# A change to a kernel

A Trainium2 kernel in raw Bass. Each change is traced through the code before it is run; then its result is given, and at the end why.

## The inputs

From the reference program:

~~~python
D_MODEL = 1024
BATCH = 1
SEQ = 2048
DEPTH = 1
DEC_BATCH = 1
DEC_SEQ = 32
PAST_LEN = 512
CHUNK = 64
PAST_CHUNKS = 8
ATT_WINDOW = PAST_CHUNKS * CHUNK
BAND = ATT_WINDOW + CHUNK
MIX_W = D_MODEL
ATT_W = MIX_W // 2
CONV_W = MIX_W - ATT_W
HEAD_DIM = 64
N_HEADS = ATT_W // HEAD_DIM
REL_CLIP = 128
N_REL = 2 * REL_CLIP + 1
CONV_WIDTH = 31
CONV_HIST = CONV_WIDTH - 1
D_FF = -(-8 * D_MODEL // (3 * 256)) * 256
PLE_DIM = 256
IN_COLS = 3 * ATT_W + 2 * CONV_W
EPS = 1e-6
NEG = -1e30
kernel_name = 'hybrid_chunk_attn_conformer_conv_step'
_drawn_inputs = setup_inputs
def setup_inputs(seed: int = 0) -> dict:
    key = jax.random.key(seed)
    ks = jax.random.split(key, 23)
    rows = min(ATT_WINDOW, PAST_LEN)
    def nrm(k, shape, scale):
        return jax.random.normal(k, shape, jnp.float32) * scale
    return {
        'x_prompt': nrm(ks[0], (BATCH, SEQ, D_MODEL), 1.0),
        'x_sample': nrm(ks[1], (DEC_BATCH, DEC_SEQ, D_MODEL), 1.0),
        'p_prompt': nrm(ks[2], (DEPTH, BATCH, SEQ, PLE_DIM), 1.0),
        'p_sample': nrm(ks[3], (DEPTH, DEC_BATCH, DEC_SEQ, PLE_DIM), 1.0),
        'cache_k': nrm(ks[4], (DEPTH, DEC_BATCH, rows, N_HEADS, HEAD_DIM), 1.0),
        'cache_v': nrm(ks[5], (DEPTH, DEC_BATCH, rows, N_HEADS, HEAD_DIM), 0.5),
        'state_conv': nrm(ks[6], (DEPTH, DEC_BATCH, CONV_HIST, CONV_W), 0.5),
        'g_mix': 1.0 + nrm(ks[7], (DEPTH, D_MODEL), 0.02),
        'w_in': nrm(ks[8], (DEPTH, D_MODEL, IN_COLS), D_MODEL ** -0.5),
        'q_gain': 1.0 + nrm(ks[9], (DEPTH, HEAD_DIM), 0.02),
        'k_gain': 1.0 + nrm(ks[10], (DEPTH, HEAD_DIM), 0.02),
        'rel_bias': nrm(ks[11], (DEPTH, N_HEADS, N_REL), 0.1),
        'conv_w': nrm(ks[12], (DEPTH, CONV_WIDTH, CONV_W), CONV_WIDTH ** -0.5),
        'conv_b': nrm(ks[13], (DEPTH, CONV_W), 0.01),
        'conv_ln_g': 1.0 + nrm(ks[14], (DEPTH, CONV_W), 0.02),
        'conv_ln_b': nrm(ks[15], (DEPTH, CONV_W), 0.01),
        'w_out': nrm(ks[16], (DEPTH, MIX_W, D_MODEL), MIX_W ** -0.5),
        'g_ffn': 1.0 + nrm(ks[17], (DEPTH, D_MODEL), 0.02),
        'w_gate_up': nrm(ks[18], (DEPTH, D_MODEL, 2 * D_FF), D_MODEL ** -0.5),
        'w_down': nrm(ks[19], (DEPTH, D_FF, D_MODEL), D_FF ** -0.5),
        'g_ple': 1.0 + nrm(ks[20], (DEPTH, D_MODEL), 0.02),
        'w_ple_gate': nrm(ks[21], (DEPTH, D_MODEL, D_MODEL), D_MODEL ** -0.5),
        'w_ple_proj': nrm(ks[22], (DEPTH, PLE_DIM, D_MODEL), PLE_DIM ** -0.5),
    }
def setup_inputs(seed=0):
    import zlib
    import numpy as np
    out = dict(_drawn_inputs(seed))
    spreads = {}
    factors = {'q_gain': 31.469,
     'rel_bias': 8.0,
     'conv_b': 7.398,
     'conv_ln_g': 6.148,
     'conv_ln_b': 25.997,
     'g_ffn': 4.444,
     'g_ple': 64.0}
    for name, (base, spread) in spreads.items():
        noise = np.random.default_rng([zlib.crc32(name.encode()), seed]).standard_normal(out[name].shape)
        drawn = base * np.exp(spread * noise) if base else spread * noise
        out[name] = __import__('jax').numpy.asarray(drawn.astype(out[name].dtype))
    for name, factor in factors.items():
        out[name] = (out[name] * factor).astype(out[name].dtype)
    return out
~~~

## The kernel

This version passes the check below. Parts that the changes do not touch are left out, as marked.

~~~python
from contextlib import ExitStack
import concourse.bass as bass
from concourse import mybir
F32 = mybir.dt.float32
F32R = mybir.dt.float32r
ACT = mybir.ActivationFunctionType
ALU = mybir.AluOpType
AX = mybir.AxisListType
P = 128
D = 1024
SEQ, DEC = 2048, 32
NT = SEQ + DEC
# ... lines 13 to 15 left out
AW = 512
CT = AW // P
HEADS, HD = 8, 64
CHUNK, PAST = 64, 512
TAPS, HIST = 31, 30
# ... lines 21 to 28 left out
V_GMIX, V_GFFN, V_GPLE, V_GQ, V_GK, V_CB, V_LG, V_LB, V_CW = 0, 8, 16, 24, 25, 26, 30, 34, 38
NVEC = V_CW + CT * TAPS
GPAD = HIST + SEQ + HIST + DEC
CW = 32
NCH = N // CW
# ... lines 34 to 36 left out
        def sb(name, shape, dt=F32, until=None):
            return (until or ctx).enter_context(nc.sbuf_tensor(name, shape, dt))
# ... lines 39 to 60 left out
def gw_load(sp, t, gw, w, ch, arrived):
    rows = t["o_g"].rearrange("(c p) n -> p c n", p=P)
    at = w * N + ch * CW if ch < NCH - 1 else w * N + ((w >> 2) * HIST + ch * CW)
    sp.dma_start(gw[:, :, ch, :], rows[:, :, bass.ds(at, HIST + CW)]).then_inc(arrived, 16)
def constants(nc, t, c, s):
    with ExitStack() as ctx:
        vec_in, raw_in, passed, cleared, filled, shaped, zeroed, high, low = (
# ... lines 68 to 73 left out
        rows = t["o_g"].rearrange("(c p) n -> p c n", p=P)
# ... lines 75 to 124 left out
def passes(nc, out, w, u, kts, first, last):
    mm = None
    for n, (kw, ku) in enumerate(kts):
        for j, (wp, up) in enumerate(((0, 0), (0, 1), (1, 0))):
            mm = nc.tensor.matmul(out, w[wp](kw), u[up](ku), start=first and n == 0 and j == 0,
                                  stop=last and n == len(kts) - 1 and j == 2)
    return mm
class WeightRing:
# ... lines 133 to 143 left out
    def high(self, act, v, pair, slot, kts):
        act.wait_ge(self.loaded[slot], pair * 16 + 16)
        act.wait_ge(self.used, v + 1)
        self.nc.scalar.activation(self.hi[:, slot, 0:kts, :], self.raw[:, slot, 0:kts, :],
                                  ACT.Copy).then_inc(self.hi_done, 1)
# ... lines 149 to 154 left out
def project(nc, t, c, s):
    NU = 20
    QK, VU, GU = 8, 8, 12
    FIN = 10
    with ExitStack() as ctx:
        def sb(name, shape, dt=F32):
            return ctx.enter_context(nc.sbuf_tensor("a_" + name, shape, dt))
        def ps(name, shape):
            return ctx.enter_context(nc.psum_tensor("a_" + name, shape, F32))
        def sem(name):
            return ctx.enter_context(nc.semaphore("a_" + name))
# ... lines 166 to 182 left out
        ps_rs = ps("ps_rs", [P, 512])
        ps_ss = ps("ps_ss", [P, 512])
        ps_bc = ps("ps_bc", [P, 2, 512])
        ps_vt = ps("ps_vt", [P, 2, 512])
        u_read = sem("u_read")
        x_in, x_hi, x_lo, x_sq, x_sum = sem("x_in"), sem("x_hi"), sem("x_lo"), sem("x_sq"), sem("x_sum")
        rs_mm, rs_sd, rs = sem("rs_mm"), sem("rs_sd"), sem("rs")
        z_out, z_sq = sem("z_out"), sem("z_sq")
        ss_mm, ss_sd, ss_r = sem("ss_mm"), sem("ss_sd"), sem("ss_r")
        bc_mm, zn_out, znh_out, znl_out = sem("bc_mm"), sem("zn_out"), sem("znh_out"), sem("znl_out")
        v_tr, v_out, vh_out, vl_out = sem("v_tr"), sem("v_out"), sem("vh_out"), sem("vl_out")
        sig_out, glu_out = sem("sig_out"), sem("glu_out")
        st_qk = [sem("st_q"), sem("st_k")]
        st_v = sem("st_v")
        st_glu = [sem("st_g0"), sem("st_g1")]
# ... lines 198 to 203 left out
        def _(sp):
# ... lines 205 to 210 left out
            sp.sem_inc(st_v, 48)
            for q in range(2):
                sp.sem_inc(st_qk[q], (32, 48)[q])
                sp.sem_inc(st_glu[q], 32)
            with sp.Fori(0, NB) as b:
                for i in range(NU):
# ... lines 217 to 223 left out
                    if FIN <= i < FIN + QK:
                        j = i - FIN
                        m, q = j // 2, j % 2
                        rows = slice(m * P, (m + 1) * P)
                        sp.wait_ge(znl_out, b * QK + (j + 1))
                        sp.dma_start(s["qk"[q] + "h"][rows, bass.ds(b * N, N)], znh[:, q, :].bitcast(F32)).then_inc(st_qk[q], 16)
                        sp.dma_start(s["qk"[q] + "l"][rows, bass.ds(b * N, N)], znl[:, q, :].bitcast(F32)).then_inc(st_qk[q], 16)
                        if q:
                            sp.dma_start(t["o_k"][rows, bass.ds(b * N, N)], zn[:, q, :]).then_inc(st_qk[q], 16)
                    if i == VU + CT:
                        sp.wait_ge(vl_out, b * CT + CT)
                        for dst, src in ((t["o_v"], vt[:, :, :]), (s["vh"], vh[:, :, :].bitcast(F32)),
                                         (s["vl"], vl[:, :, :].bitcast(F32))):
                            sp.dma_start(dst[bass.ds(b * N, N), :].rearrange("(g p) d -> p g d", p=TG),
                                         src).then_inc(st_v, 16)
                    if i > GU and i % 2:
                        m = (i - GU) // 2
                        sp.wait_ge(glu_out, b * CT + (m + 2))
                        rows, cut = slice(m * P, (m + 1) * P), N - DEC
                        sp.dma_start(t["o_g"][rows, bass.ds(b * N + HIST, cut)],
                                     glu[:, m % 2, 0:cut]).then_inc(st_glu[m % 2], 16)
                        sp.dma_start(t["o_g"][rows, bass.ds(b * N + (b >> 2) * HIST + (HIST + cut), DEC)],
                                     glu[:, m % 2, cut:N]).then_inc(st_glu[m % 2], 16)
# ... lines 247 to 253 left out
        def _(act):
# ... lines 255 to 257 left out
            def split_x(k):
                nc.scalar.activation(uh[:, k, :], x[:, k, :], ACT.Identity,
                                     scale=vec[:, V_GMIX + k:V_GMIX + k + 1]).then_inc(x_hi, 1)
            def sqrt_rs(n):
                act.wait_ge(rs_mm, n)
                nc.scalar.activation(sd[:, :], ps_rs[:, 0:N], ACT.Sqrt, scale=1.0 / D,
                                     bias=c["eps"][:, :]).then_inc(rs_sd, 1)
            ring.high(act, 0, 0, 0, KD)
# ... lines 266 to 268 left out
            ring.high(act, 1, 0, 1, KD)
            square_x(16)
            sqrt_rs(1)
            with act.Fori(0, NB) as b:
                for i in range(NU):
# ... lines 274 to 281 left out
                    ring.high(act, b * NU + (i + 2), b * (NU // 2) + (i + 2) // 2, i % 2, KD)
# ... lines 283 to 289 left out
                    if i == QK:
                        act.wait_ge(ss_mm, b * QK + QK)
                        nc.scalar.activation(sd16[:, :], ps_ss[0:16, 0:N], ACT.Sqrt, scale=1.0 / HD,
                                             bias=c["eps"][0:16, :]).then_inc(ss_sd, 1)
                        sqrt_rs(b + 2)
                    if VU < i <= VU + CT:
# ... lines 296 to 298 left out
                        nc.scalar.activation(vh[:, :, m * P:(m + 1) * P],
                                             ps_vt[0:TG, m % 2, :].rearrange("p (g d) -> p g d", g=NG),
                                             ACT.Copy).then_inc(vh_out, 1)
                    if FIN <= i < FIN + QK:
# ... lines 303 to 305 left out
                        nc.scalar.activation(znh[:, q, :], zn[:, q, :], ACT.Copy).then_inc(znh_out, 1)
# ... lines 307 to 318 left out
        def _(dve):
            def sum_x(n):
                dve.wait_ge(x_sq, n)
                nc.vector.tensor_reduce(out=ssum[:, :], in_=xsq[:, :, :].rearrange("p k n -> p n k"),
                                        axis=AX.X, op=ALU.add).then_inc(x_sum, 1)
            def split_x(n, k):
                dve.wait_ge(x_hi, n + (k + 1))
                nc.vector.scalar_tensor_tensor(ul[:, k, :], x[:, k, :], vec[:, V_GMIX + k:V_GMIX + k + 1],
                                               uh[:, k, :].bitcast(F32), ALU.mult, ALU.subtract).then_inc(x_lo, 1)
# ... lines 328 to 330 left out
            dve.sem_inc(z_out, 2)
            dve.sem_inc(glu_out, 1)
            with dve.Fori(0, NB) as b:
                for i in range(NU):
# ... lines 335 to 347 left out
                    dst = zqk[:, i, :] if i < QK else z[:, i % 2, :]
                    nc.vector.tensor_tensor(dst, acc[:, i % 2, 0:N], rstd[:, :], ALU.mult).then_inc(z_out, 1)
# ... lines 350 to 352 left out
                    if VU < i <= VU + CT:
                        m = i - 1 - VU
                        cols = slice(m * P, (m + 1) * P)
# ... lines 356 to 358 left out
                        nc.vector.tensor_tensor(vl[:, :, cols], tr, vh[:, :, cols].bitcast(F32),
                                                ALU.subtract).then_inc(vl_out, 1)
                    if FIN <= i < FIN + QK:
# ... lines 362 to 370 left out
                        nc.vector.tensor_tensor(znl[:, q, :], zn[:, q, :], znh[:, q, :].bitcast(F32),
                                                ALU.subtract).then_inc(znl_out, 1)
# ... lines 373 to 380 left out
        def _(pe):
            pe.sem_inc(ring.used, 2)
# ... lines 383 to 386 left out
            with pe.Fori(0, NB) as b:
                for i in range(NU):
# ... lines 389 to 392 left out
                    if i == 0:
                        for k in range(KD):
                            pe.wait_ge(x_lo, b * KD + (k + 1))
                            mm = passes(nc, acc[:, 0, 0:N], w, u, [(k, k)], k == 0, k == KD - 1)
                    elif i == NU - 1:
                        for k in range(KD):
                            mm = passes(nc, acc[:, i % 2, 0:N], w, u, [(k, k)], k == 0, k == KD - 1)
                            if k < KD - 1:
                                mm.then_inc(u_read, 1)
                    else:
                        mm = passes(nc, acc[:, i % 2, 0:N], w, u, [(k, k) for k in range(KD)], True, True)
                    mm.then_inc(ring.used, 1)
# ... lines 405 to 415 left out
                            pe.wait_ge(vl_out, b * CT + (m - 1))
                        for g in range(NG):
                            tr = nc.tensor.transpose(ps_vt[0:TG, m % 2, g * P:(g + 1) * P],
                                                     z[:, (i - 1) % 2, g * TG:(g + 1) * TG], c["ident"][:, :])
                        tr.then_inc(v_tr, 1)
                    if FIN <= i < FIN + QK:
                        j = i - FIN
                        pe.wait_ge(ss_r, b + 1)
                        if j >= 2:
                            pe.wait_ge(zn_out, b * QK + (j - 1))
                        nc.tensor.matmul(ps_bc[:, j % 2, 0:N], c["selT"][:, j, :], r16[:, :], start=True,
                                         stop=True).then_inc(bc_mm, 1)
def attend(nc, t, c, s):
    PQ, GT, WIN, PW = P, 6, 6 * P, 5 * P
    UG = 2 * HEADS
    HP = HEADS // 2
    with ExitStack() as ctx:
        def sb(name, shape, dt=F32):
            return ctx.enter_context(nc.sbuf_tensor("b_" + name, shape, dt))
        def ps(name, shape):
            return ctx.enter_context(nc.psum_tensor("b_" + name, shape, F32))
        def sem(name):
            return ctx.enter_context(nc.semaphore("b_" + name))
        bias = sb("bias", [P, HEADS, PW])
# ... lines 440 to 452 stand in the diff
        q_in = [sem(f"q_in{hp}") for hp in range(HP)]
        sc_turn, q_turn = sem("sc_turn"), sem("q_turn")
        qk_done, sc_done, ex_done, rinv_done, pn_done, tr_done = (sem(n) for n in (
# ... lines 456 to 462 stand in the diff
                    "bias0": (first - j) * P}
        FIRST = [{"g": g, "slot": g % 2, "pairs": [pair(j, 4 - 2 * g) for j in range(2)]} for g in range(2)]
        SAMPLE = {"g": 8, "slot": 0,
                  "pairs": [{"q0": 0, "j": 0, "mq": DEC, "tile0": 0, "keys": [P] * 4 + [DEC], "bias0": 0}]}
        def inner(it):
            return [{"g": it * 2 + (2 + k), "slot": k, "pairs": [pair(j, j) for j in range(2)]} for k in range(2)]
        def sections(eng, run):
            run(FIRST, 0, 0, 0)
            with eng.Fori(0, 3) as it:
                run(inner(it), it * (2 * UG) + 2 * UG, it * (2 * HP) + 2 * HP, it * 2 + 2)
            run([SAMPLE], 8 * UG, 8 * HP, 8)
        def units(groups):
# ... lines 475 to 480 stand in the diff
                return [(k, wd, 0, DEC) for k, wd in enumerate(ps_[0]["keys"])]
# ... lines 482 to 494 stand in the diff
            return d.rearrange("(c p) n -> p c n", p=P)
        block = ctx.enter_context(nc.Block())
        @block.sync
        def _(sp):
            def load_window(g):
                sl, at = g["slot"], g["g"]
                short = (2 - at) * 2 * PQ if isinstance(at, int) and at < 2 else 0
                k0 = at * (2 * PQ) - (PAST - short)
                for dst, src in ((kh, "kh"), (kl, "kl")):
                    sp.dma_start(dst[:, sl, :, short:WIN].bitcast(F32),
                                 rows(s[src])[:, :, bass.ds(k0, WIN - short)]).then_inc(win_in[sl], 16)
                for dst, src in ((vh, "vh"), (vl, "vl")):
                    sp.dma_start(dst[:, sl, short // P:GT, :].bitcast(F32),
                                 s[src][bass.ds(k0, WIN - short), :].rearrange("(t p) d -> p t d", p=P)).then_inc(win_in[sl], 16)
            def load_q(n, c0, width):
                for hp in range(HP):
                    if not (isinstance(n, int) and n == 0):
                        sp.wait_ge(qk_done, n * UG + 4 * (hp + 1) - UG)
                        sp.sem_inc(q_turn, 1)
                    for dst, src in ((qh, "qh"), (ql, "ql")):
# ... lines 515 to 523 stand in the diff
            ext = t["ext"]
            sp.dma_start(bias[:, :, :], bass.AP(ext.tensor, P - 1, [[EXT - 1, P], [P * EXT, HEADS], [1, PW]])).then_inc(bias_in, 16)
# ... lines 526 to 532 stand in the diff
                sp.wait_ge(pv_done, n * HP + HP)
            for k in range(2):
                group(k, False)
                load_window({"g": 2 + k, "slot": k})
            with sp.Fori(0, 2) as it:
                for k in range(2):
                    group(it * 2 + (2 + k), False)
                    load_window({"g": it * 2 + (4 + k), "slot": k})
            group(6, False)
            new = bass.ds(SEQ, DEC)
            for dst, name in ((kh, "kh"), (kl, "kl")):
                sp.dma_start(dst[:, 0, :, PAST:PAST + DEC].bitcast(F32), rows(s[name])[:, :, new]).then_inc(win_in[0], 16)
                sp.dma_start(dst[:, 0, :, 0:PAST].bitcast(F32),
                             s["c" + name].rearrange("p (c n) -> p c n", c=HP)).then_inc(win_in[0], 16)
            for dst, name in ((vh, "vh"), (vl, "vl")):
                sp.dma_start(dst[0:DEC, 0, 4, :].bitcast(F32), s[name][new, :]).then_inc(win_in[0], 16)
                sp.dma_start(dst[:, 0, 0:4, :].bitcast(F32),
# ... lines 550 to 556 stand in the diff
            pool.wait_ge(gw_in, 16 * NCH)
            n = 0
            for ct in range(CT):
                yc = y[:, ct, :].rearrange("p (a b) -> p a b", b=CW)
                w0 = V_CW + ct * TAPS
                nc.gpsimd.tensor_scalar(yc, gw[:, ct, :, 0:CW], vec[:, w0:w0 + 1],
                                        vec[:, V_CB + ct:V_CB + ct + 1], ALU.mult, ALU.add).then_inc(cv_step, 1)
            for k in range(1, TAPS):
                for ct in range(CT):
                    yc = y[:, ct, :].rearrange("p (a b) -> p a b", b=CW)
                    tc = tmp[:, :].rearrange("p (a b) -> p a b", b=CW)
                    wk = V_CW + ct * TAPS + k
                    pool.wait_ge(cv_step, CT + 2 * n)
                    nc.gpsimd.tensor_scalar(tc, gw[:, ct, :, k:k + CW], vec[:, wk:wk + 1], 0.0,
                                            ALU.mult, ALU.add).then_inc(cv_step, 1)
                    pool.wait_ge(cv_step, CT + 2 * n + 1)
                    nc.gpsimd.tensor_tensor(yc, yc, tc, ALU.add).then_inc(cv_step, 1)
                    n += 1
        @block.vector
        def _(dve):
            dve.wait_ge(bias_in, 16)
            nc.vector.memset(bias[0:CHUNK, :, PW - CHUNK:PW], NEG).then_inc(masked, 1)
            nc.vector.memset(bias[CHUNK:P, :, 0:CHUNK], NEG).then_inc(masked, 1)
# ... lines 580 to 606 stand in the diff
                                            ALU.mult).then_inc(pn_done, 1)
# ... lines 608 to 614 stand in the diff
                    u = us[last_of[k]]
                    wd = 2 * PQ if u["mq"] == P else DEC
# ... lines 617 to 638 stand in the diff
        def _(act):
# ... lines 640 to 649 stand in the diff
                def high(i):
                    u = us[i]
# ... lines 652 to 680 stand in the diff
        def _(pe):
            def run(groups, n0, k0, g0):
# ... lines 683 to 689 stand in the diff
                        got = 64 * 4 + 16 * 8 if mq != P else u["g"] * 32 + (64 - 32 * sl)
                        pe.wait_ge(win_in[sl], got)
                    if u["hh"] == 0 and u["j"] == 0:
# ... lines 693 to 712 stand in the diff
                    u = us[k * per]
                    todo = products(groups[u["group"]])
                    n = len(todo)
                    if part == 0:
                        pe.wait_ge(ptl_done, n0 + per * (k + 1))
                        if k >= 2:
                            pe.wait_ge(atl_done, k0 + (k - 1))
                    mm = None
                    for x in range(n * part // per, n * (part + 1) // per):
                        a, wd, q0, nq = todo[x]
                        for j, (pt, vt) in enumerate(((pth, vh), (ptl, vh), (pth, vl))):
                            mm = nc.tensor.matmul(ps_o[:, k % 2, :, q0:q0 + nq],
                                                  vt[0:wd, u["slot"], a, u["hp"] * P:(u["hp"] + 1) * P],
                                                  pt[0:wd, k % 2, a, :, q0:q0 + nq],
# ... lines 727 to 738 stand in the diff
                    values(us[-1]["quad"], part)
            sections(pe, run)
def finish(nc, t, c, s):
    OU, HF = 8, KF // 2
    HU = 2 * HF + KD
    GU = [OU, OU + HU]
    DU = [g + 2 * HF for g in GU]
    E0 = OU + 2 * HU
    NU = E0 + KD
    KE = KD + KP
    T0 = KF + KD
    NTAP = CT * TAPS
    with ExitStack() as ctx:
        def sb(name, shape, dt=F32):
            return ctx.enter_context(nc.sbuf_tensor("c_" + name, shape, dt))
        def ps(name, shape):
            return ctx.enter_context(nc.psum_tensor("c_" + name, shape, F32))
        def sem(name):
            return ctx.enter_context(nc.semaphore("c_" + name))
        ring = WeightRing(nc, ctx, "c_", HF)
        h = sb("h", [P, KD, N])
        mh, ml = (sb(n, [P, KD, N], F32R) for n in ("mh", "ml"))
        uh, ul = (sb(n, [P, KD, N], F32R) for n in ("uh", "ul"))
        hh, hl = (sb(n, [P, HF, N], F32R) for n in ("hh", "hl"))
        p = sb("p", [P, KP, N])
# ... lines 764 to 771 left out
        acc, acc_p = ps("acc", [P, 2, 512]), ps("acc_p", [P, 2, 512])
        ps_n, ps_c = ps("ps_n", [P, 512]), ps("ps_c", [P, 512])
        x_in = [sem(f"x_in{m}") for m in range(KD)]
        mix_in, p_in, p_hi, p_lo, gw_in = (sem(n) for n in ("mix_in", "p_in", "p_hi", "p_lo", "gw_in"))
        left = sem("left")
        u_hi, u_lo, sq_out, sum_out = (sem(n) for n in ("u_hi", "u_lo", "sq_out", "sum_out"))
        n_mm, n_sd, n_r = sem("n_mm"), sem("n_sd"), sem("n_r")
        sig_out, gs_out, hid_out, hid_hi, hid_lo = (sem(n) for n in (
            "sig_out", "gs_out", "hid_out", "hid_hi", "hid_lo"))
        e_out, y_out = sem("e_out"), sem("y_out")
        stored = [sem("stored0"), sem("stored1")]
        tap = sem("tap")
        cv_sum, cv_mm, cv_xc, cv_sq, cv_sd, cv_r, cv_xn, cv_aff, cv_out, cv_hi, cv_lo = (sem("cv_" + n) for n in (
            "sum", "mm", "xc", "sq", "sd", "r", "xn", "aff", "out", "hi", "lo"))
# ... lines 786 to 795 left out
        def weights(sp, u):
            kind, half, m = place(u)
            if kind == "out":
                src = t["w_out"][m * P:(m + 1) * P, :]
            elif kind == "gu":
                r = half * 2 * HF + m
                src = t["w_gu"][r * P:(r + 1) * P, :]
            elif kind == "down":
                src = t["w_down"][m * P:(m + 1) * P, half * HF * P:(half + 1) * HF * P]
            else:
                src = t["w_ple"][m * P:(m + 1) * P, :]
            ring.load(sp, src, u % 2, ktiles(u))
        def phases(eng, b, step, fstep, cut=0, peel=0, first=0):
            for u in range(OU):
                step(b, u)
            for half in range(2):
# ... lines 812 to 814 left out
                with eng.Fori(start, HF - cut // 2 - peel) as f:
# ... lines 816 to 818 left out
                for u in range(DU[half] - cut, DU[half] + KD):
# ... lines 820 to 823 left out
        def mix_load(sp, b):
            for dst, src in ((mh, "mh"), (ml, "ml")):
                sp.dma_start(dst[:, 0:CT, :].bitcast(F32),
                             s[src].rearrange("(k p) n -> p k n", p=P)[:, :, bass.ds(b * N, N)]).then_inc(mix_in, 16)
# ... lines 828 to 832 left out
        def _(sp):
# ... lines 834 to 842 left out
            for q in range(2):
                sp.sem_inc(stored[q], 16)
            def step(b, u):
                if u >= E0:
                    m = u - E0
                    sp.wait_ge(y_out, b * KD + (m + 1))
                    sp.dma_start(t["o_y"][bass.ds(b * P, P), m * N:(m + 1) * N], yo[:, m % 2, :]).then_inc(stored[m % 2], 16)
# ... lines 850 to 868 left out
            for q in range(2):
                sp.wait_ge(ring.loaded[q], 16 * (NU * NB // 2 + 2))
                sp.wait_ge(stored[q], 16 * (1 + NB * KD // 2))
# ... lines 872 to 876 left out
        def _(act):
            ring.high(act, 0, 0, 0, KD)
            ring.high(act, 1, 0, 1, KD)
            def tail(n, stage):
# ... lines 881 to 883 left out
                elif stage == "sd":
                    act.wait_ge(cv_mm, n * 2 + 2)
                    nc.scalar.activation(csd[:, :], ps_c[:, 0:N], ACT.Sqrt, scale=1.0 / AW, bias=c["eps"][:, :]).then_inc(cv_sd, 1)
                elif stage == "high":
                    act.wait_ge(cv_out, n + 1)
                    nc.scalar.activation(mh[:, CT:KD, :], cx[:, :, :], ACT.Copy).then_inc(cv_hi, 1)
                else:
                    act.wait_ge(cv_xn, n * CT + (stage + 1))
                    gain, off = (vec[:, v + stage:v + stage + 1] for v in (V_LG, V_LB))
                    nc.scalar.activation(cx[:, stage, :], y[:, stage, :], ACT.Identity, scale=gain, bias=off).then_inc(cv_aff, 1)
                    act.wait_ge(cv_aff, n * (2 * CT) + (2 * stage + 1))
                    nc.scalar.activation(y[:, stage, :], y[:, stage, :], ACT.Sigmoid, scale=gain, bias=off).then_inc(cv_aff, 1)
            def tile_out(b, u, n, m, gain):
                act.wait_ge(left, b * NU + (u + 3))
                nc.scalar.activation(uh[:, m, :], h[:, m, :], ACT.Identity,
                                     scale=vec[:, gain + m:gain + m + 1]).then_inc(u_hi, 1)
# ... lines 900 to 907 left out
            def norm(b, i):
                act.wait_ge(n_mm, b * 2 + (i + 1))
                nc.scalar.activation(sd[:, :], ps_n[:, 0:N], ACT.Sqrt, scale=1.0 / D, bias=c["eps"][:, :]).then_inc(n_sd, 1)
            def step(b, u):
                v = u + 2
                kind, half, m = place(u)
                ring.high(act, b * NU + v, b * (NU // 2) + v // 2, v % 2, ktiles(v % NU))
# ... lines 915 to 923 left out
                if u == 3:
                    act.wait_ge(p_in, b * 16 + 16)
                    nc.scalar.activation(ph[:, :, :], p[:, :, :], ACT.Copy).then_inc(p_hi, 1)
# ... lines 927 to 934 left out
                if u == E0 + 5:
                    tail(b + 1, "high")
            def fstep(b, half, f):
                n, kts = half * HF, ktiles(DU[half]) if isinstance(f, int) else KD
                ring.high(act, b * NU + f * 2 + (GU[half] + 2), b * (NU // 2) + f + (GU[half] // 2 + 1), 0, kts)
                act.wait_ge(left, b * NU + f * 2 + (GU[half] + 3))
                nc.scalar.activation(sig[:, :], g[:, :], ACT.Sigmoid).then_inc(sig_out, 1)
                ring.high(act, b * NU + f * 2 + (GU[half] + 3), b * (NU // 2) + f + (GU[half] // 2 + 1), 1, kts)
                act.wait_ge(hid_out, b * KF + f + (n + 1))
                nc.scalar.activation(hh[:, bass.ds(f, 1), :], hid[:, :].unsqueeze(1), ACT.Copy).then_inc(hid_hi, 1)
            for stage in ("square", "sd", 0, 1, 2, 3, "high"):
# ... lines 946 to 949 left out
        def _(pool):
# ... lines 951 to 954 left out
            def fstep(b, half, f):
                for j in range(2):
                    ring.low(pool, b * NU + f * 2 + (GU[half] + j + 2), j, ktiles(DU[half]) if isinstance(f, int) else KD)
# ... lines 958 to 960 left out
        def _(dve):
            dve.sem_inc(left, 2)
            dve.sem_inc(tap, 1)
            def tail(n, stage):
                if stage == "sum":
                    nc.vector.tensor_reduce(out=csum[:, :], in_=y[:, :, :].rearrange("p c n -> p n c"),
                                            axis=AX.X, op=ALU.add).then_inc(cv_sum, 1)
                elif stage == "center":
                    dve.wait_ge(cv_mm, n * 2 + 1)
                    for ct in range(CT):
                        nc.vector.scalar_tensor_tensor(y[:, ct, :], ps_c[:, 0:N], -1.0 / AW, y[:, ct, :],
                                                       ALU.mult, ALU.add).then_inc(cv_xc, 1)
                elif stage == "sum2":
                    dve.wait_ge(cv_sq, n + 1)
                    nc.vector.tensor_reduce(out=csum[:, :], in_=cx[:, :, :].rearrange("p c n -> p n c"),
                                            axis=AX.X, op=ALU.add).then_inc(cv_sum, 1)
                elif stage == "scale":
# ... lines 978 to 980 left out
                    for ct in range(CT):
                        nc.vector.tensor_tensor(y[:, ct, :], y[:, ct, :], crs[:, :], ALU.mult).then_inc(cv_xn, 1)
# ... lines 983 to 985 left out
                else:
                    dve.wait_ge(cv_hi, n + 1)
                    nc.vector.tensor_tensor(ml[:, CT:KD, :], cx[:, :, :], mh[:, CT:KD, :].bitcast(F32),
                                            ALU.subtract).then_inc(cv_lo, 1)
            def taps(b, k, n):
                for ct in range(CT):
                    yc = y[:, ct, :].rearrange("p (a b) -> p a b", b=CW)
                    dve.wait_ge(tap, b * NTAP + (n * CT + ct - CT + 2))
                    nc.vector.scalar_tensor_tensor(
                        yc, gw[:, ct, :, bass.ds(k, CW)], vec[:, bass.ds(k + (V_CW + ct * TAPS), 1)], yc,
# ... lines 996 to 1076 left out
        def _(pe):
# ... lines 1078 to 1080 left out
            U = [lambda k: uh[:, k, :], lambda k: ul[:, k, :]]
            M = [lambda k: mh[:, k, :], lambda k: ml[:, k, :]]
            H = [lambda k: hh[:, k, :], lambda k: hl[:, k, :]]
            E = [lambda k: ph[:, k, :], lambda k: pl[:, k, :]]
            ALL = [(k, k) for k in range(KD)]
# ... lines 1086 to 1088 left out
            def first_use(b, i, out, wq):
                pe.wait_ge(u_lo, b * (2 * KD) + (KD * (i + 1) - 2))
                passes(nc, out, wq, U, ALL[:KD - 2], True, False)
                for k in range(KD - 2, KD):
                    pe.wait_ge(u_lo, b * (2 * KD) + (KD * i + k + 1))
                    mm = passes(nc, out, wq, U, [(k, k)], False, k == KD - 1)
# ... lines 1095 to 1098 left out
            def step(b, u):
# ... lines 1100 to 1106 left out
                if u == 0:
                    passes(nc, out, w(q), M, ALL[:CT], True, False)
                    pe.wait_ge(cv_lo, b + 1)
                    mm = passes(nc, out, w(q), M, ALL[CT:], False, True)
                elif kind == "out":
                    mm = passes(nc, out, w(q), M, ALL, True, True)
                elif kind == "down":
                    if m == 0:
# ... lines 1115 to 1117 left out
                        mm = passes(nc, out, w(q), H, [(HF - 1, HF - 1)], False, True)
                    else:
                        mm = passes(nc, out, w(q), H, [(k, k) for k in range(HF)], True, True)
                else:
# ... lines 1122 to 1126 left out
                    mm = first_use(b, 1, out, w(q)) if m == 0 else passes(nc, out, w(q), U, ALL, True, True)
# ... lines 1128 to 1134 left out
            def fstep(b, half, f):
                for j in range(2):
                    pe.wait_ge(ring.lo_done, b * NU + f * 2 + (GU[half] + j + 1))
                    pe.wait_ge(left, b * NU + f * 2 + (GU[half] + j + 1))
                    if isinstance(f, int) and half == j == 0:
                        mm = first_use(b, 0, acc[:, j, 0:N], w(j))
                    else:
                        mm = passes(nc, acc[:, j, 0:N], w(j), U, ALL, True, True)
# ... lines 1143 to 1149 left out
def kernel(x_prompt, x_sample, p_prompt, p_sample, cache_k, cache_v, state_conv, g_mix, w_in, q_gain, k_gain,
# ... lines 1151 to 1168 left out
    part = [wi[AW * i:AW * (i + 1)] for i in range(5)]
# ... lines 1170 to 1209 left out
~~~

## The check

Each version is built for the chip and then run in the instruction-level simulator with its race detector on. The run must end, and the outputs must be finite and agree with the reference within bounds. A version can fail by a data race, a semaphore race, a deadlock, NaN or inf, wrong values, a read of memory that it has not written, or a refusal by the build. The simulator fills memory that was never written with NaN and refuses most reads of bytes that still belong to an earlier tile.

## Change 1, to the kernel above

~~~diff
--- before.py
+++ after.py
@@ -440,13 +440,12 @@
         qh, ql = (sb(n, [P, HP, 2 * PQ], F32R) for n in ("qh", "ql"))
         kh, kl = (sb(n, [P, 2, HP, WIN], F32R) for n in ("kh", "kl"))
         vh, vl = (sb(n, [P, 2, GT, AW], F32R) for n in ("vh", "vl"))
-        pr = sb("pr", [P, 2, PW])
-        nmx, rsum, rinv = sb("nmx", [P, 2]), sb("rsum", [P, 2]), sb("rinv", [P, 2])
+        pr = sb("pr", [P, 3, PW])
+        nmx, rsum, rinv = sb("nmx", [P, 3]), sb("rsum", [P, 3]), sb("rinv", [P, 3])
         pth, ptl = (sb(n, [P, 2, GT, 2, 2 * PQ], F32R) for n in ("pth", "ptl"))
-        ath, atl = (sb(n, [P, HP, 2 * PQ], F32R) for n in ("ath", "atl"))
+        ath, atl = (sb(n, [P, 2, 2 * PQ], F32R) for n in ("ath", "atl"))
         tmp = sb("tmp", [P, N])
-        ps_s = ps("ps_s", [P, 2, 2, 512])
-        ps_t = ps("ps_t", [P, 1024])
+        ps_s, ps_t = ps("ps_s", [P, 3 * 512]), ps("ps_t", [P, 3 * 512])
         ps_o = ps("ps_o", [P, 2, 2, 2 * PQ])
         bias_in, masked, gw_in = sem("bias_in"), sem("masked"), sem("gw_in")
         win_in = [sem("win_in0"), sem("win_in1")]
@@ -456,7 +455,7 @@
             "qk_done", "sc_done", "ex_done", "rinv_done", "pn_done", "tr_done"))
         pth_done, ptl_done, pv_done, ath_done, atl_done = (sem(n) for n in (
             "pth_done", "ptl_done", "pv_done", "ath_done", "atl_done"))
-        stored = sem("stored")
+        stored = [sem("stored0"), sem("stored1")]
         cv_step = sem("cv_step")
         def pair(j, first):
             return {"q0": j * PQ, "j": j, "mq": PQ, "tile0": first, "keys": [P] * (j + 5 - first),
@@ -475,6 +474,9 @@
             return [{**p, "slot": g["slot"], "hp": hp, "hh": hh, "g": g["g"], "group": k, "w": sum(p["keys"]),
                      "quad": k * HP + hp}
                     for k, g in enumerate(groups) for hp in range(HP) for p in g["pairs"] for hh in range(2)]
+        def out_at(us, i):
+            per = 4 if us[0]["mq"] == P else 2
+            return i // per - 1 + 1 if i % per == per - 1 and i // per >= 1 else 0
         def products(g):
             ps_ = g["pairs"]
             if len(ps_) == 1:
@@ -482,13 +484,17 @@
             lo, lo1 = ps_[0]["tile0"], ps_[1]["tile0"]
             whole = [(a, P, 0, 2 * PQ) for a in range(lo1, 5)]
             return whole + [(a, P, 0, PQ) for a in range(lo, lo1)] + [(5, P, PQ, PQ)]
-        def pieces(u):
+        def banks(i, keys):
+            base, cut = (i % 2) * PW, 512 * (i % 2 + 1)
+            return [(base, min(cut, base + keys))] + ([(cut, base + keys)] if base + keys > cut else [])
+        def pieces(i, u):
             mq, full, q0, a = u["mq"], sum(k == P for k in u["keys"]), u["q0"], u["tile0"]
-            flat = ps_t[:, 0:full * P].rearrange("p (t q) -> p t q", q=P)[:, :, 0:mq]
+            base = (i % 2) * PW
+            flat = ps_t[:, base:base + full * P].rearrange("p (t q) -> p t q", q=P)[:, :, 0:mq]
             out = [(flat, lambda tl: tl[:, u["quad"] % 2, a:a + full, u["hh"], q0:q0 + mq])]
             if full < len(u["keys"]):
                 k = u["keys"][-1]
-                out.append((ps_t[0:k, full * P:full * P + mq],
+                out.append((ps_t[0:k, base + full * P:base + full * P + mq],
                             lambda tl: tl[0:k, u["quad"] % 2, a + full, u["hh"], q0:q0 + mq]))
             return out
         def rows(d):
@@ -515,9 +521,10 @@
                         sp.dma_start(dst[:, hp, 0:width].bitcast(F32),
                                      s[src][hp * P:(hp + 1) * P, bass.ds(c0, width)]).then_inc(q_in[hp], 16)
             def store_group(n, c0, width):
-                sp.wait_ge(atl_done, n * HP + HP)
-                for dst, src in ((s["mh"], ath), (s["ml"], atl)):
-                    sp.dma_start(rows(dst)[:, :, c0], src[:, :, 0:width].bitcast(F32)).then_inc(stored, 16)
+                for hp in range(HP):
+                    sp.wait_ge(atl_done, n * HP + (hp + 1))
+                    for dst, src in ((s["mh"], ath), (s["ml"], atl)):
+                        sp.dma_start(dst[hp * P:(hp + 1) * P, c0], src[:, hp % 2, 0:width].bitcast(F32)).then_inc(stored[hp % 2], 16)
             G = 2 * PQ
             load_q(0, 0, G)
             load_window(FIRST[0])
@@ -526,7 +533,8 @@
             for ch in range(NCH):
                 gw_load(sp, t, c["gw"], 0, ch, gw_in)
             load_window(FIRST[1])
-            sp.sem_inc(stored, 32)
+            for q in range(2):
+                sp.sem_inc(stored[q], 32)
             def group(n, last):
                 load_q(n + 1, SEQ if last else (n + 1) * G, DEC if last else G)
                 store_group(n, bass.ds(n * G, G), G)
@@ -550,7 +558,8 @@
                              s["c" + name].rearrange("p (c n) -> p c n", c=HP)).then_inc(win_in[0], 16)
             group(7, True)
             store_group(8, bass.ds(SEQ, DEC), DEC)
-            sp.wait_ge(stored, 32 * 10)
+            for q in range(2):
+                sp.wait_ge(stored[q], 32 * (1 + 9 * HP // 2))
         @block.gpsimd
         def _(pool):
             y, gw, vec = c["y"], c["gw"], c["vec"]
@@ -580,27 +589,24 @@
             def run(groups, n0, k0, g0):
                 us = units(groups)
                 last_of = {u["quad"]: i for i, u in enumerate(us)}
-                quad_done = {i: q for q, i in last_of.items()}
                 def scores(i):
-                    u, half = us[i], us[i]["w"] // 2
-                    mq, h = u["mq"], 2 * u["hp"] + u["hh"]
+                    u = us[i]
+                    mq, h, w, base = u["mq"], 2 * u["hp"] + u["hh"], u["w"], (i % 2) * PW
                     dve.wait_ge(masked, 2)
                     dve.wait_ge(qk_done, n0 + (i + 1))
-                    if i >= 2:
-                        dve.wait_ge(tr_done, n0 + (i - 1))
+                    if i >= 3:
+                        dve.wait_ge(tr_done, n0 + (i - 2))
                     dve.sem_inc(sc_turn, 1)
                     nc.vector.tensor_tensor_reduce(
-                        out=pr[0:mq, i % 2, 0:2 * half].rearrange("p (a b) -> p a b", a=2),
-                        in0=ps_s[0:mq, i % 2, :, 0:half],
-                        in1=bias[0:mq, h, u["bias0"]:u["bias0"] + 2 * half].rearrange("p (a b) -> p a b", a=2),
-                        scale=-1.0, scalar=3e38, op0=ALU.add, op1=ALU.min,
-                        accum_out=nmx[0:mq, i % 2:i % 2 + 1]).then_inc(sc_done, 1)
+                        out=pr[0:mq, i % 3, 0:w], in0=ps_s[0:mq, base:base + w],
+                        in1=bias[0:mq, h, u["bias0"]:u["bias0"] + w], scale=-1.0, scalar=3e38, op0=ALU.add,
+                        op1=ALU.min, accum_out=nmx[0:mq, i % 3:i % 3 + 1]).then_inc(sc_done, 1)
                 def normalise(i):
                     u = us[i]
-                    mq, w, q = u["mq"], u["w"], i % 2
+                    mq, w, q = u["mq"], u["w"], i % 3
                     dve.wait_ge(ex_done, n0 + (i + 1))
-                    if not (isinstance(n0, int) and n0 + i < 2):
-                        dve.wait_ge(pn_done, n0 + (i - 1))
+                    if i >= 3:
+                        dve.wait_ge(pn_done, n0 + (i - 2))
                     nc.vector.reciprocal(rinv[0:mq, q:q + 1], rsum[0:mq, q:q + 1]).then_inc(rinv_done, 1)
                     dve.wait_ge(rinv_done, n0 + (i + 1))
                     nc.vector.tensor_scalar(pr[0:mq, q, 0:w], pr[0:mq, q, 0:w], rinv[0:mq, q:q + 1], None,
@@ -608,7 +614,7 @@
                 def low(i):
                     u = us[i]
                     dve.wait_ge(pth_done, n0 + (i + 1))
-                    for src, dst in pieces(u):
+                    for src, dst in pieces(i, u):
                         last = nc.vector.tensor_tensor(dst(ptl), src, dst(pth).bitcast(F32), ALU.subtract)
                     last.then_inc(ptl_done, 1)
                 def out_low(k):
@@ -617,22 +623,20 @@
                     dve.wait_ge(ath_done, k0 + (k + 1))
                     for hh in range(2):
                         part = slice(HD * hh, HD * hh + HD)
-                        last = nc.vector.tensor_tensor(atl[part, u["hp"], 0:wd], ps_o[part, k % 2, hh, 0:wd],
-                                                       ath[part, u["hp"], 0:wd].bitcast(F32), ALU.subtract)
+                        last = nc.vector.tensor_tensor(atl[part, k % 2, 0:wd], ps_o[part, k % 2, hh, 0:wd],
+                                                       ath[part, k % 2, 0:wd].bitcast(F32), ALU.subtract)
                     last.then_inc(atl_done, 1)
                 scores(0)
                 scores(1)
                 normalise(0)
                 for i in range(len(us)):
+                    if i + 2 < len(us):
+                        scores(i + 2)
                     if i + 1 < len(us):
                         normalise(i + 1)
                     low(i)
-                    if i + 2 < len(us):
-                        scores(i + 2)
-                    if i >= 4 and i - 4 in quad_done and quad_done[i - 4] >= 0 and us[i]["mq"] == P:
-                        out_low(quad_done[i - 4])
-                    if i >= 2 and us[i]["mq"] != P and i - 2 in quad_done:
-                        out_low(quad_done[i - 2])
+                    if out_at(us, i):
+                        out_low(out_at(us, i) - 1)
                 out_low(us[-1]["quad"])
             sections(dve, run)
         @block.scalar
@@ -640,10 +644,9 @@
             def run(groups, n0, k0, g0):
                 us = units(groups)
                 last_of = {u["quad"]: i for i, u in enumerate(us)}
-                quad_done = {i: q for q, i in last_of.items()}
                 def exp(i):
                     u = us[i]
-                    mq, w, q = u["mq"], u["w"], i % 2
+                    mq, w, q = u["mq"], u["w"], i % 3
                     act.wait_ge(sc_done, n0 + (i + 1))
                     nc.scalar.activation(pr[0:mq, q, 0:w], pr[0:mq, q, 0:w], ACT.Exp, scale=-1.0,
                                          bias=nmx[0:mq, q:q + 1], accum_out=rsum[0:mq, q:q + 1]).then_inc(ex_done, 1)
@@ -652,29 +655,26 @@
                     act.wait_ge(tr_done, n0 + (i + 1))
                     if u["quad"] >= 2:
                         act.wait_ge(pv_done, k0 + (u["quad"] - 1))
-                    for src, dst in pieces(u):
+                    for src, dst in pieces(i, u):
                         last = nc.scalar.activation(dst(pth), src, ACT.Copy)
                     last.then_inc(pth_done, 1)
                 def out_high(k):
                     u = us[last_of[k]]
                     wd = 2 * PQ if u["mq"] == P else DEC
                     act.wait_ge(pv_done, k0 + (k + 1))
-                    if u["hp"] == 0:
-                        act.wait_ge(stored, g0 * 32 + 32 * (u["group"] + 1))
+                    act.wait_ge(stored[k % 2], g0 * 64 + 32 * (k // 2 + 1))
                     for hh in range(2):
                         part = slice(HD * hh, HD * hh + HD)
-                        last = nc.scalar.activation(ath[part, u["hp"], 0:wd], ps_o[part, k % 2, hh, 0:wd], ACT.Copy)
+                        last = nc.scalar.activation(ath[part, k % 2, 0:wd], ps_o[part, k % 2, hh, 0:wd], ACT.Copy)
                     last.then_inc(ath_done, 1)
                 exp(0)
                 exp(1)
                 for i in range(len(us)):
-                    high(i)
                     if i + 2 < len(us):
                         exp(i + 2)
-                    if i >= 4 and us[i]["mq"] == P and i - 4 in quad_done:
-                        out_high(quad_done[i - 4])
-                    if i >= 2 and us[i]["mq"] != P and i - 2 in quad_done:
-                        out_high(quad_done[i - 2])
+                    high(i)
+                    if out_at(us, i):
+                        out_high(out_at(us, i) - 1)
                 out_high(us[-1]["quad"])
             sections(act, run)
         @block.tensor
@@ -683,7 +683,7 @@
                 us = units(groups)
                 per = len(us) // (HP * len(groups))
                 def scores(i):
-                    u, half = us[i], us[i]["w"] // 2
+                    u = us[i]
                     part, ct = slice(HD * u["hh"], HD * u["hh"] + HD), u["hp"]
                     mq, sl, q0, at = u["mq"], u["slot"], u["q0"], u["tile0"] * P
                     if i == 0 or us[i - 1]["group"] != u["group"]:
@@ -693,20 +693,22 @@
                         pe.wait_ge(q_in[ct], u["g"] * 32 + 32)
                     if i >= 2:
                         pe.wait_ge(sc_done, n0 + (i - 1))
-                    for a in range(2):
-                        keys = slice(at + a * half, at + (a + 1) * half)
+                    for a, z in banks(i, u["w"]):
+                        k0 = at - (i % 2) * PW
                         for j, (qt, kt) in enumerate(((qh, kh), (qh, kl), (ql, kh))):
-                            mm = nc.tensor.matmul(ps_s[0:mq, i % 2, a, 0:half], qt[part, ct, q0:q0 + mq],
-                                                  kt[part, sl, ct, keys], start=j == 0, stop=j == 2)
+                            mm = nc.tensor.matmul(ps_s[0:mq, a:z], qt[part, ct, q0:q0 + mq],
+                                                  kt[part, sl, ct, k0 + a:k0 + z], start=j == 0, stop=j == 2)
                     mm.then_inc(qk_done, 1)
                 def transposes(i):
                     u = us[i]
                     mq = u["mq"]
                     pe.wait_ge(pn_done, n0 + (i + 1))
-                    if i >= 1:
-                        pe.wait_ge(ptl_done, n0 + i)
+                    if i >= 2:
+                        pe.wait_ge(ptl_done, n0 + (i - 1))
+                    base = (i % 2) * PW
                     for k, wd in enumerate(u["keys"]):
-                        mm = nc.tensor.transpose(ps_t[0:wd, k * P:k * P + mq], pr[0:mq, i % 2, k * P:k * P + wd],
+                        mm = nc.tensor.transpose(ps_t[0:wd, base + k * P:base + k * P + mq],
+                                                 pr[0:mq, i % 3, k * P:k * P + wd],
                                                  c["ident"][0:mq, 0:mq])
                     mm.then_inc(tr_done, 1)
                 def values(k, part):
@@ -727,12 +729,12 @@
                                                   start=x == 0 and j == 0, stop=x == n - 1 and j == 2)
                     if part == per - 1:
                         mm.then_inc(pv_done, 1)
-                scores(0)
-                scores(1)
+                for i in range(3):
+                    scores(i)
                 for i in range(len(us)):
                     transposes(i)
-                    if i + 2 < len(us):
-                        scores(i + 2)
+                    if i + 3 < len(us):
+                        scores(i + 3)
                     if i >= per:
                         values(i // per - 1, i % per)
                 for part in range(per):
~~~

### Trace

1. The diff, hunk by hunk.
   - Buffers: `pr`, `nmx`, `rsum`, `rinv` go from 2 to 3 slots, and `ath`/`atl` from HP=4 slots to 2. `ps_s` goes from `[P,2,2,512]` to `[P,1536]`, and `ps_t` from `[P,1024]` to `[P,1536]`.
   - `stored` becomes two semaphores.
   - `out_at`, `banks` and `pieces(i, u)` are added or changed; score and transpose buffers now sit at `base = (i % 2) * PW`.
   - `store_group` stores per hp; the pre-increment and the final wait are split per slot.
   - DVE: `scores` uses a flat range and `i % 3`, `normalise` waits three back, and the loop order changes.
   - ACT: `exp` moves ahead of `high`, and `out_high` waits on `stored[k % 2]`.
   - PE: scores are split by `banks`, transposes wait on `ptl_done` two back, and the prologue has three scores.

2. Space. Per partition `pr` grows by 640*4 = 2560 bytes. `ath` and `atl` shrink by 2*256*4 = 2048 bytes each, so SBUF use falls. PSUM was 4+2+2 = 8 banks and is now 3+3+2 = 8 banks. This closes.

3. Do `ath`/`atl` with two slots stay ordered? Slot q starts at 32. Quad k of a run at group g0 waits `g0 * 64 + 32 * (k // 2 + 1)`. Each group adds two hp times two DMAs times 16 = 64 per slot. For k=2, g0=0 the wait is 64: 32 preset plus both stores of k=0. The store of k itself needs `atl_done`, which follows `ath_done`, which follows this wait, so only one pair of DMAs is in flight per slot. The final wait 32*(1+18) = 608 equals 32 + 9*64. This closes.

4. Can two slots deadlock with SP? `group(n)` runs `load_q(n+1)` before any store of group n, and its last wait is `qk_done` >= 16n+16. PE issues scores(16n+15) in trip 16n+12. The first `out_high` that needs a store of group n is quad 4n+2, at trip 4*(4n+3)+3 = 16n+15. SP is released earlier. For SAMPLE (8 units, per=2), quad 2 comes at i=7 and `store_group(8)` follows `group(7)`, which needs only group 7 work. No cycle here.

5. `out_at`: for per=4, i=7 gives 7//4 = 1, so quad 0; i=31 gives 7, so quad 6; the last quad follows the loop. PE finishes `values(0, 3)` at i=7 after `transposes(7)` and `scores(10)`, and scores(10) needs `sc_done` 9, which DVE `scores(8)` gave at trip 6. ACT and DVE wait for quad 0 only after their own trip-7 work. No cycle.

6. Pipeline start: PE scores(2) waits `sc_done` n0+1, given by DVE scores(0). DVE scores(3) at trip 1 waits `qk_done` 4, which PE gives after transposes(0), which needs `pn_done` 1 from the DVE prologue. DVE scores(3) also waits `tr_done` n0+1, so `pr` slot 0 has been read. In a middle trip, scores(20) waits `tr_done` n0+18, which is transposes(17), and 17%3 = 20%3 = 2. `rinv` reuse waits `pn_done` n0+(i-2), which is normalise(i-3). At a run change, slots 0 and 1 were last used by units 30 and 31; DVE low(31) waited on `pth_done`, itself behind `tr_done` 32 of that run. This closes.

7. Matmul ranges: for odd i, `k0 = at - 640` and a=640 gives key column `at`, as intended. `k0` is local to `scores`. `banks` yields (0,512),(512,640) for even units and (640,1024),(1024,1280) for odd ones with 640 keys, so no matmul crosses a bank. Transposes at 640+128k end at 1024 and 1280, also without crossing. Each three-matmul group closes before the next start in the shared bank, so cleared written-bits cost no data.

8. Can PE write a bank that DVE reads? Unit widths decide. FIRST group 0 has `pair(j, 4)`, widths 128 and 256; group 1 has `pair(j, 2)`, widths 384 and 512. Even units then stay in columns 0 to 511, bank 0, and odd units start at 640, in bank 1, with group 1's wide ones reaching 1152, bank 2. The buffers do not share a bank in FIRST.

9. In `inner(it)` the pairs are `pair(j, j)`, five tiles, w=640. Even unit 0 is columns 0:640, banks 0 and 1. Odd unit 1 is 640:1280, banks 1 and 2. Bank 1 holds 512:640 of the even unit and 640:1024 of the odd one.

10. Lines that could order them: DVE reads `in0=ps_s[0:mq, base:base + w]` after `dve.wait_ge(qk_done, n0 + (i + 1))`. PE writes unit i after `pe.wait_ge(sc_done, n0 + (i - 1))` and only for i>=2. For unit 1 of the run no `sc_done` wait exists: once scores(0) increments `qk_done`, DVE may read 0:640 while PE writes 640:1024 with its first three matmuls. A middle trip, i=17: PE waits `sc_done` n0+16, which is DVE unit 15; DVE unit 16, columns 0:640, is left free to run against PE writing 640:1024. The `win_in` and `q_in` waits concern DMAs only, and `sc_turn` has no wait in the PE scores lines. Partitions are 0 to 127 on both sides, so all quadrants match.

11. The Trainium skill's PSUM page says that a TensorE write and a VectorE access in one bank and quadrant at once raise `PSUM_COLLISION`, even at disjoint columns, and that guarding goes by bank and quadrant, not by address. Disjoint columns therefore do not close this. The old layout gave each slot two banks of its own.

12. `ps_t` has the same fault. transposes(i) waits `ptl_done` n0+(i-1), which is low(i-2). ACT `high(i-1)` and DVE `low(i-1)` may still read their half while PE writes the other half in bank 1. For the last two units of an `inner(it)` run, where no `exp(i+2)` with its `sc_done` wait precedes it, ACT high(i) needs `tr_done` and a `pv_done` of an older quad, so it can also overlap DVE low(i-1) in bank 1: two readers, which the same page also counts as a collision. Before, `ptl_done` n0+i kept all three apart. SAMPLE, with w=544, shares bank 1 too.

13. `ps_o` is one bank per `k % 2` (2*256 fp32) and keeps its guards: `out_high` waits `pv_done`, `out_low` waits `ath_done`, and values of quad k waits `atl_done` k0+(k-1). This closes.

14. Weighing: counts, slots, deadlock and addresses hold. The fault is bank 1 of `ps_s` shared by alternate 640-wide units, met first in the Fori groups, with the same sharing in `ps_t`. Byte ranges are disjoint, so values would agree; the failure needs a bank-level check, and the check's race class covers bank conflicts. The forecast is a PSUM bank conflict between PE and DVE.

Verdict before the run: it fails with a data race (chance of passing: 14 in 100).

### Result

The version failed with a data race.

~~~text
PsumBankConflict: PSUM bank conflict (core 0): PE WRITE(b_ps_s) and the earlier PE WRITE(b_ps_s) both use PSUM bank 1, partitions 0-31, and nothing orders them: the earlier instruction is PE instruction #2832 and engine PE is only synchronized with PE instructions through #2811. PSUM collision: two Tensor Engine matmuls from different row tiles (stationary operands at SBUF partitions 0 and 64, tiling mode 64x128) write the same PSUM bank quadrant (partitions 0-127 and 0-127) without ordering. The PE array runs different row tiles of one tiling mode concurrently; on trn2 this is NRT error 1004 (PSUM_COLLISION) at 4 or more fp32 columns per matmul and silently wrong sums at 1-2 columns.
Prior Instruction I-4581 :  PE Matmult out=[dt.float32@b_ps_s_set+512:[[1536, 128], [1, 128]]] in=[dt.float32r@b_kh_set+512:[[6144, 64], [1, 128]], dt.float32r@b_ql_set:[[1024, 64], [1, 128]]] start_tensor_calc=False stop_tensor_calc=True tile_size=(64, 128) tile_position=(0, 0)  update:S[b_qk_done]++1
Current Instruction I-4582 :  PE Matmult out=[dt.float32@b_ps_s_set+640:[[1536, 128], [1, 384]]] in=[dt.float32r@b_kh_set+393216:[[6144, 64], [1, 384]], dt.float32r@b_qh_set+65536:[[1024, 64], [1, 128]]] start_tensor_calc=True stop_tensor_calc=False tile_size=(64, 128) tile_position=(64, 0) 
~~~

## Trying a fix

The message is PE against PE, which step 10, with DVE as the other party, did not name. I-4581 ends an even, `hh` 0 unit: columns 512:640, `tile_position=(0, 0)`. I-4582 starts the next, odd unit: columns 640:1024, position (64, 0). Both lie in bank 1, and queue order does not separate row tiles. The packing `base = (i % 2) * PW` set this off; `sc_done` n0+(i-1) covers only unit i-2. A repair must put unit i's bank-1 matmuls behind DVE's read of unit i-1: `sc_done` n0+i, which implies its `qk_done`. This also closes steps 10 and 11, whereas four banks for `ps_s` would undo the packing. Step 12's slip in `ps_t` needs `ptl_done` n0+i before the first bank-1 transpose: `k` 4 when even, 0 when odd.

~~~diff
--- before.py
+++ after.py
@@ -695,4 +695,6 @@
                         pe.wait_ge(sc_done, n0 + (i - 1))
                     for a, z in banks(i, u["w"]):
+                        if i and a // 512 == 1:
+                            pe.wait_ge(sc_done, n0 + i)
                         k0 = at - (i % 2) * PW
                         for j, (qt, kt) in enumerate(((qh, kh), (qh, kl), (ql, kh))):
@@ -708,4 +710,6 @@
                     base = (i % 2) * PW
                     for k, wd in enumerate(u["keys"]):
+                        if i and k == (4, 0)[i % 2]:
+                            pe.wait_ge(ptl_done, n0 + i)
                         mm = nc.tensor.transpose(ps_t[0:wd, base + k * P:base + k * P + mq],
                                                  pr[0:mq, i % 3, k * P:k * P + wd],
~~~

Every bank-1 user of `ps_s` and `ps_t` now follows the last reader of the previous unit; banks 0 and 2 keep the older waits. The new risk is a cycle. PE `scores(i+3)` needs DVE `scores(i+2)`, which needs `qk_done` n0+i+3 and `tr_done` n0+i, both already issued; `transposes(i)` needs `low(i-1)`, which needs only `transposes(i-1)` and earlier work. Space is unchanged. A fault hidden behind the first, in the three slots or the split stores, remains possible. Chance of passing: 85 in 100.

The patched version passed the check.

The run confirms that the two waits together pass; neither was tested alone, and no chip ran them. The patch cures the fault and keeps the packing, but gives up overlap of neighbouring units wherever they meet bank 1. "banks 0 and 2 keep the older waits" is too narrow: on an odd unit the wait precedes its bank-2 work in PE's queue, so that is held too. In `FIRST`, where neighbours share no bank, it is not needed.

## Why change 1 failed

The rule is in the message and agrees with the Trainium skill's PSUM page: different row tiles of one tiling mode run concurrently, so queue order does not separate their writes to one bank quadrant. Before the change `ps_s` was `[P, 2, 2, 512]`, which gave alternate units separate banks. Units i and i-2 shared banks, but had the same `hh` and the `sc_done` wait. A chip would be harmed: these matmuls are far above the 4 fp32 columns given for error 1004.

The trace in hindsight. The trace reached the cause partly. Steps 9 and 10 decided it: bank 1 shared by adjacent 640-wide units, and no `sc_done` wait for unit 1. The colliding pair was missed.

Step 7 is false where it says "Each three-matmul group closes before the next start in the shared bank": adjacent units lie in row tiles 0 and 64, and nothing ordered them.

Step 14 is false in its forecast of "a PSUM bank conflict between PE and DVE". The message names two PE writes. Its "Byte ranges are disjoint, so values would agree" is also false of a chip: the message gives silently wrong sums for small matmuls, and the PSUM page says that colliding reads return wrong data even at disjoint columns.

The PE and DVE overlap of step 10 follows from the same layout, but no run reported it. Nor did one report the fault in `ps_t` of step 12; the patched version guards both, so its pass does not show either of them alone.

To carry over. When PSUM buffers are packed so that neighbouring units share a bank, check TensorE writes against each other too: if their SBUF operands put them in different row tiles of one tiling mode, such as those at partitions 0 and 64 here, and their outputs meet in one bank and quadrant, program order on PE does not separate them.
